# A change to a kernel

A Trainium2 kernel in Tile for eight cores. Each change is traced through the code before it is run; then its result is given, and at the end why.

## The inputs

From the reference program:

~~~python
D_MODEL = 1024
BATCH = 1
SEQ = 1024
DEPTH = 1
CHUNK = 64
MIX_WIDTH = D_MODEL
CONV_WIDTH = MIX_WIDTH // 2
RET_WIDTH = MIX_WIDTH - CONV_WIDTH
RET_HEADS = 4
RET_HEAD_DIM = RET_WIDTH // RET_HEADS
CONV_KERNEL = 31
D_FF = 4 * D_MODEL
ROPE_BASE = 10000.0
EPS = 1e-6
IN_WIDTH = 2 * CONV_WIDTH + 4 * RET_WIDTH
kernel_name = "hybrid_conv_retention_encoder"
_first_inputs = setup_float32
_narrow_inputs = setup_float32
_drawn_inputs = setup_float32
def setup_float32(seed: int = 0) -> dict:
    key = jax.random.key(0)
    ks = jax.random.split(key, 16)
    f32 = jnp.float32
    nrm = lambda k, shape, scale: jax.random.normal(k, shape, f32) * scale
    return {
        "x": nrm(ks[0], (BATCH, SEQ, D_MODEL), 1.0),
        "norm1_g": 1.0 + nrm(ks[1], (DEPTH, D_MODEL), 0.02),
        "w_in": nrm(ks[2], (DEPTH, D_MODEL, IN_WIDTH), D_MODEL ** -0.5),
        "conv_w": nrm(ks[3], (DEPTH, CONV_KERNEL, CONV_WIDTH), CONV_KERNEL ** -0.5),
        "conv_b": nrm(ks[4], (DEPTH, CONV_WIDTH), 0.02),
        "conv_ln_g": 1.0 + nrm(ks[5], (DEPTH, CONV_WIDTH), 0.02),
        "conv_ln_b": nrm(ks[6], (DEPTH, CONV_WIDTH), 0.02),
        "ret_norm_g": 1.0 + nrm(ks[7], (DEPTH, RET_WIDTH), 0.02),
        "w_out": nrm(ks[8], (DEPTH, MIX_WIDTH, D_MODEL), MIX_WIDTH ** -0.5),
        "norm2_g": 1.0 + nrm(ks[9], (DEPTH, D_MODEL), 0.02),
        "w_ff1": nrm(ks[10], (DEPTH, D_MODEL, D_FF), D_MODEL ** -0.5),
        "w_ff2": nrm(ks[11], (DEPTH, D_FF, D_MODEL), D_FF ** -0.5),
        "final_g": 1.0 + nrm(ks[12], (D_MODEL,), 0.02),
    }
def setup_float32(seed=0):
    import zlib
    import numpy as np
    out = dict(_first_inputs(seed))
    spreads = {}
    factors = {'norm1_g': 2.859,
     'conv_b': 15.958,
     'conv_ln_g': 46.488,
     'conv_ln_b': 52.475,
     'ret_norm_g': 20.415,
     'norm2_g': 10.484,
     'final_g': 8.263}
    for name, (base, spread) in spreads.items():
        noise = np.random.default_rng([zlib.crc32(name.encode()), seed]).standard_normal(out[name].shape)
        drawn = base * np.exp(spread * noise) if base else spread * noise
        out[name] = __import__('jax').numpy.asarray(drawn.astype(out[name].dtype))
    for name, factor in factors.items():
        out[name] = (out[name] * factor).astype(out[name].dtype)
    return out
def setup_float32(seed=0):
    out = dict(_narrow_inputs(seed))
    wider = {'conv_ln_g': 4.18, 'conv_ln_b': 3.82, 'ret_norm_g': 3.73, 'final_g': 3.23}
    for name, times in wider.items():
        mean = out[name].mean()
        out[name] = (mean + times * (out[name] - mean)).astype(out[name].dtype)
    return out
def setup_float32(seed=0):
    import zlib
    import numpy as np
    out = dict(_drawn_inputs(seed))
    spreads = {}
    factors = {}
    for name, (base, spread) in spreads.items():
        noise = np.random.default_rng([zlib.crc32(name.encode()), seed]).standard_normal(out[name].shape)
        drawn = base * np.exp(spread * noise) if base else spread * noise
        out[name] = __import__('jax').numpy.asarray(drawn.astype(out[name].dtype))
    for name, factor in factors.items():
        out[name] = (out[name] * factor).astype(out[name].dtype)
    return out
def setup_inputs():
    return {k: jnp.asarray(v).astype(jnp.bfloat16) for k, v in setup_float32(0).items()}
~~~

## The kernel

This version passes the check below. Lines that stand in the diff are not repeated here, as marked.

~~~python
import numpy as np
import ml_dtypes
import concourse.bass as bass
from concourse import mybir
from concourse.libnrt import (
    get_dma_mask_from_physical,
    logical_to_physical_core_id,
    PhysicalAddress,
)
BF = mybir.dt.bfloat16
F32 = mybir.dt.float32
ALU = mybir.AluOpType
ACTF = mybir.ActivationFunctionType
ENG = mybir.EngineType
EPS = 1e-6
S, D, H, HD = 1024, 1024, 4, 128
NT = 31
P = 128
FF_LOC = 2048
def input_shard_spec():
    return {
        "w_ff1": (None, None, "hbm"),
        "w_ff2": (None, "hbm", None),
    }
TA = 128 + 64 + 16 + 24 + 62
TB = 512 + 512 + 256
def _tables():
    pos = np.arange(S, dtype=np.float64)
    inv = 10000.0 ** (-np.arange(0, HD, 2, dtype=np.float64) / HD)
    ang = pos[:, None] * inv[None, :]
    lg = np.log(1.0 - np.exp2(-5.0 - np.arange(H, dtype=np.float64)))
    gq = np.exp(lg[None, :] * (pos[:, None] - 512.0))
    gk = np.exp(-lg[None, :] * (pos[:, None] - 512.0)) * HD ** -0.5
    j = np.arange(P)[:, None]
    i = np.arange(P)[None, :]
    ta = np.zeros((8, P, TA))
    tb = np.zeros((8, P, TB))
    for r in range(8):
        par = r % 2
        blocks = (r, r ^ 1)
        heads = (2 * par, 2 * par + 1)
        cs, sn = [], []
        for gt in (gk, gq):
            for b in blocks:
                rows = slice(b * P, (b + 1) * P)
                for h in heads:
                    cs.append(np.cos(ang[rows]) * gt[rows, h : h + 1])
                    sn.append(np.sin(ang[rows]) * gt[rows, h : h + 1])
        dm = []
        for h in heads:
            same = (j // 64) == (i // 64)
            dm.append(np.where(i >= j, 1.0, np.where(same, np.exp(2.0 * lg[h] * (j - i)), 0.0)))
        tb[r] = np.concatenate(cs + sn + dm, axis=1)
        mask = np.zeros((P, 16))
        for s in range(8):
            mask[:, s] = float(s % 2 == par and s // 2 < r // 2)
        mask[0:32, 8] = float(blocks[0] > 0)
        mask[32:64, 8] = float(blocks[1] > 0)
# ... lines 59 to 65 stand in the diff
        sel = np.zeros((P, 62))
        for a in range(2):
            for t in range(NT):
                sel[t * 4 + 2 * par + a, a * NT + t] = 0.5
        ta[r] = np.concatenate([np.eye(P), np.tile(np.eye(64), (2, 1)), mask, perm, sel], axis=1)
    f = ml_dtypes.bfloat16
    return ta.reshape(8 * P, TA).astype(f), tb.reshape(8 * P, TB).astype(f)
def _peer(arm, rank):
    base = arm.logical - arm.logical % 8
    phys = logical_to_physical_core_id(base + rank, arm.node_id_4, trn_type="TRN2")
    pa = PhysicalAddress.from_phys(phys % 128, node_id=arm.node_id_4)
    mask = get_dma_mask_from_physical(arm.pa.phys, pa.phys)
    return pa, mask
def kernel(tc, ins, outs):
    nc = tc.nc
    out = outs[0]
    V, A, G, T = nc.vector, nc.scalar, nc.gpsimd, nc.tensor
    MUL, ADD, SUB = ALU.mult, ALU.add, ALU.subtract
    groups = [list(range(8))]
    ta_np, tb_np = _tables()
    taba = nc.inline_tensor(ta_np, name="taba")
    tabb = nc.inline_tensor(tb_np, name="tabb")
    pid = nc.partition_id()
    par = pid % 2
    npar = (pid + 1) % 2
    row0 = pid * P
    prow0 = (pid // 2) * 256 + npar * P
    halo0 = ((pid + 7) % 8) * P + 96
    phalo0 = (((pid // 2) * 2 + npar + 7) % 8) * P + 96
    x = ins["x"]
    w_in = ins["w_in"][0]
    def gate(ins_, *after):
        for a in after:
            tc.add_manual_dep(
                ins_.ins,
                a.ins.name,
                mybir.DependencyInfo(mybir.DependencyClass.Sync, mybir.DependencyReason.DATA),
                reason="load after",
            )
    from contextlib import ExitStack
    with ExitStack() as es:
        es.enter_context(nc.allow_low_precision("bf16 matmul operands"))
        wp = es.enter_context(tc.tile_pool(name="wp", bufs=1))
        sp = es.enter_context(tc.tile_pool(name="sp", bufs=1))
        rp = es.enter_context(tc.tile_pool(name="rp", bufs=2))
        pm = es.enter_context(tc.tile_pool(name="pm", bufs=4, space=bass.MemoryType.PSUM))
        pt = es.enter_context(tc.tile_pool(name="pt", bufs=2, space=bass.MemoryType.PSUM))
        pc = es.enter_context(tc.tile_pool(name="pc", bufs=1, space=bass.MemoryType.PSUM))
        def bank(name):
            return pm.tile([P, 512], F32, name=name, tag="mm")
        def tbank(name):
            return pt.tile([P, 8, P], BF, name=name, tag="tp")
# ... lines 118 to 124 stand in the diff
        gat = S_([P, 8, D], "gat")
        es.enter_context(
            tc.manual_schedule(engines={ENG.PE, ENG.Activation, ENG.DVE, ENG.SP})
        )
        ca = S_([P, TA], "ca")
        cb = S_([P, TB], "cb")
# ... lines 131 to 137 stand in the diff
        wg = wp.tile([P, 8, 256], BF, name="wg")
        wag = wp.tile([P, 8, 2, 256], BF, name="wag", tag="wag")
        wo = wp.tile([P, 8, D], BF, name="wo")
        w1 = wp.tile([P, 8, FF_LOC], BF, name="w1")
        w2 = wp.tile([P, 16, D], BF, name="w2")
        ld = nc.sync.dma_start
        ld(out=xo[:, 0], in_=x[0, bass.ds(row0, P), :])
# ... lines 145 to 192 stand in the diff
            sems=7,
        ) as cc:
            s_state, s_c, s_r, s_h, s_f, s_g0, s_g1 = cc.sems
            def to_peer(dst, src, sem):
                for arm in tc.SwitchCoreId(engines=[ENG.Pool], n=128):
                    pa, mask = _peer(arm, (arm.logical % 8) ^ 1)
                    cc.remote_dma(dst, src, remote_sem=sem, pid=pa.pnc, routing_id=pa.rid, dma_engine_mask=mask)
                    cc.wait_inc(sem, mask.bit_count(), acquire=[dst])
            pwm = bank("pwm")
            for _ in range(7):
                T.matmul(pwm[:], zer[:, 0:P], zer[:], start=True, stop=True)
            tp1 = bank("tp1")
            T.matmul(tp1[:, 0:8], n1r[:], ident[0:8, 0:8], start=True, stop=True)
# ... lines 206 to 232 stand in the diff
                    w64[:, ct],
                    r64.unsqueeze(1).to_broadcast([P, NT, 64]),
                    wT[:, ct].unsqueeze(2).to_broadcast([P, NT, 64]),
                    MUL,
                )
            kq = S_([P, 8, P], "kq")
            rot = S_([P, 8, P], "rot")
            tA = S_([P, 8, P], "tA")
            tB = S_([P, 8, P], "tB")
            vb = S_([P, 4, P], "vb")
            def rotary(sl):
                q4 = kq[:, sl].rearrange("p h (t c) -> p h t c", t=2)
                a4 = tA[:, sl].rearrange("p h (t c) -> p h t c", t=2)
                b4 = tB[:, sl].rearrange("p h (t c) -> p h t c", t=2)
                o4 = rot[:, sl].rearrange("p h (t c) -> p h t c", t=2)
                c3, s3 = cosT[:, sl], sinT[:, sl]
                V.tensor_tensor(a4, q4, c3.unsqueeze(2).to_broadcast([P, 4, 2, 64]), MUL)
                V.tensor_tensor(b4[:, :, 0, :], q4[:, :, 1, :], s3, MUL)
                V.tensor_tensor(b4[:, :, 1, :], q4[:, :, 0, :], s3, MUL)
                V.tensor_tensor(o4[:, :, 0, :], a4[:, :, 0, :], b4[:, :, 0, :], SUB)
                V.tensor_tensor(o4[:, :, 1, :], a4[:, :, 1, :], b4[:, :, 1, :], ADD)
            def flat(ap):
                return ap.rearrange("p a c -> p (a c)")
            for b in range(2):
                pkv = bank("pkv")
                for k in range(8):
                    T.matmul(
                        pkv[:],
                        xg[:, k, b * 160 + 32 : b * 160 + 160],
                        wkv[:, k].rearrange("p t c -> p (t c)"),
# ... lines 263 to 285 stand in the diff
                    T.matmul(
                        pq[:, b * 256 : b * 256 + 256],
                        xg[:, k, b * 160 + 32 : b * 160 + 160],
                        wq[:, k, :],
                        start=k == 0,
# ... lines 291 to 297 stand in the diff
            for h in range(2):
                for b in range(2):
                    T.matmul(
                        pT[:, h * P : (h + 1) * P], rot[:, 2 * b + h, :], vb[:, 2 * b + h, :], start=b == 0, stop=b == 1
                    )
            for c in range(4):
                T.matmul(pS[:, c * P : (c + 1) * P], rot[:, c, :], vb[:, c, :], start=True, stop=True)
            st_mine = S_([P, 256], "st_mine")
            A.activation(st_mine[:], pT[:, 0:256], ACTF.Copy)
            inc_s = cc.remote_dma_broadcast_einops(
                sall[:], st_mine[:], remote_sem=s_state, repeat="R p f -> S p R f"
            )
            trig_s = cc.last_trigger
            cc.wait_inc(s_state, inc_s, acquire=[sall[:]])
            for a, base in ((2, 512), (3, 512), (0, 0), (1, 0)):
                off = (par if a % 2 == 0 else npar) * 256 + base
                d = ld(
                    out=wo[:, 2 * a : 2 * a + 2, :],
                    in_=ins["w_out"][0][bass.ds(off, 256), :].rearrange("(k p) c -> p k c", p=P),
                )
                gate(d, trig_s)
            w1s = ins["w_ff1"][0].rearrange("(k p) c -> p k c", p=P)
            w2s = ins["w_ff2"][0].rearrange("(k p) c -> p k c", p=P)
            for f in range(2):
                ld(out=w1[:, :, f * 512 : (f + 1) * 512], in_=w1s[:, :, f * 512 : (f + 1) * 512])
            mI = S_([P, 8, P], "mI")
            G.tensor_tensor(
                mI[:], ident.unsqueeze(1).to_broadcast([P, 8, P]), msk[:, 0:8].unsqueeze(2).to_broadcast([P, 8, P]), MUL
            )
# ... lines 327 to 343 stand in the diff
            qkT = S_([P, 8, P], "qkT")
            for ct in range(2):
                pag = [bank("pga"), bank("pgb")]
                for half in (1, 0):
                    for k in range(8):
                        T.matmul(
                            pag[half][:, 0:320],
                            wag[:, k, half, ct * P : (ct + 1) * P],
                            xg[:, k, :],
                            start=k == 0,
                            stop=k == 7,
                        )
# ... lines 356 to 368 stand in the diff
            for c in range(4):
                T.matmul(psc[:, c * P : (c + 1) * P], qkT[:, c, :], qkT[:, 4 + c, :], start=True, stop=True)
            sm = S_([P, 4, P], "sm")
            V.tensor_tensor(
                sm[:].rearrange("p (b h) c -> p b (h c)", b=2),
                psc[:].rearrange("p (b h c) -> p b (h c)", b=2, c=P),
                flat(dm).unsqueeze(1).to_broadcast([P, 2, 256]),
# ... lines 376 to 385 stand in the diff
                    for i in range(2):
                        jj = t % 2
                        last = T.matmul(
                            pcv[i][64 * jj : 64 * jj + 64, ct, :],
                            w64[64 * i : 64 * i + 64, ct, t, :],
                            h3[64 * i : 64 * i + 64, :, 2 + t : 2 + t + P],
                            start=t < 2,
                            stop=t >= NT - 2,
# ... lines 394 to 408 stand in the diff
                for k in range(8):
                    T.matmul(
                        pg[:, b * 256 : b * 256 + 256],
                        xg[:, k, b * 160 + 32 : b * 160 + 160],
                        wg[:, k, :],
                        start=k == 0,
# ... lines 415 to 421 stand in the diff
                hs = slice(c * P, (c + 1) * P)
                T.matmul(po[:, hs], sm[:, c, :], vb[:, c, :], start=True, stop=False)
# ... lines 424 to 463 stand in the diff
                    for a in range(len(kk)):
                        T.matmul(
                            pw[n][:],
                            src[:, a, :],
                            wo[:, kk[a], n * 512 : (n + 1) * 512],
# ... lines 469 to 508 stand in the diff
            th2 = tbank("th2")
            hT2 = S_([P, 8, P], "hT2")
            for n in range(2):
                ns = slice(n * 512, (n + 1) * 512)
# ... lines 513 to 524 stand in the diff
                d = ld(out=w2[:, 4 * f : 4 * f + 4], in_=w2s[:, 4 * f : 4 * f + 4])
                gate(d, ht_i)
            ld(out=fg[:], in_=ins["final_g"][:].unsqueeze(0).to_broadcast([P, D]))
            for n in range(2):
                ns = slice(n * 512, (n + 1) * 512)
                V.tensor_tensor(x2[:, ns], pw[n][:], xo[:, 0, ns], ADD)
            ss2 = S_([P, 1], "ss2", F32)
            r2 = S_([P, 1], "r2", F32)
            hid = wp.tile([P, 2, 16, P], BF, name="hid", tag="wkv")
            hidv = hid[:].rearrange("p b f c -> p f b c")
            src = (hT2, hpar)
            def relu2(dst, pf):
                rl = rp.tile([P, 512], BF, name="rl")
                A.activation(rl[:], pf[:], ACTF.Relu)
                return rl
            for b in range(2):
                pf = bank("pf")
                for f in range(4):
                    for k in range(8):
                        T.matmul(
                            pf[:, f * P : (f + 1) * P],
                            w1[:, k, f * P : (f + 1) * P],
                            src[b][:, k, :],
                            start=k == 0,
                            stop=k == 7,
                        )
                rl = rp.tile([P, 512], BF, name="rl")
                A.activation(rl[:], pf[:], ACTF.Relu)
                V.tensor_tensor(hid[:, b, 0:4, :].rearrange("p f c -> p (f c)"), rl[:], rl[:], MUL)
                if b == 0:
                    A.activation(junk[:], x2[:], ACTF.Square, scale=1.0 / 32, accum_out=ss2[:])
                    V.tensor_scalar(r2[:], ss2[:], EPS, None, ADD)
                    V.reciprocal(r2[:], r2[:])
            for f in range(4, 16):
                for b in range(2):
                    if f % 4 == 0 and b == 0:
                        pfs = [bank("pf"), bank("pf")]
                    for k in range(8):
                        T.matmul(
                            pfs[b][:, (f % 4) * P : (f % 4 + 1) * P],
                            w1[:, k, f * P : (f + 1) * P],
                            src[b][:, k, :],
                            start=k == 0,
                            stop=k == 7,
                        )
                if f % 4 == 3:
                    for b in range(2):
                        rl = rp.tile([P, 512], BF, name="rl")
                        A.activation(rl[:], pfs[b][:], ACTF.Relu)
                        V.tensor_tensor(
                            hid[:, b, f - 3 : f + 1, :].rearrange("p f c -> p (f c)"), rl[:], rl[:], MUL
                        )
            fsend = S_([P, D], "fsend", tag="mI")
            for n in range(2):
                pp = bank("pp")
                for f in range(16):
                    T.matmul(pp[:], hid[:, 1, f, :], w2[:, f, n * 512 : (n + 1) * 512], start=f == 0, stop=f == 15)
                A.activation(fsend[:, n * 512 : (n + 1) * 512], pp[:], ACTF.Copy)
# ... lines 583 to 601 stand in the diff
            for arm in tc.SwitchCoreId(engines=[ENG.Pool], n=128):
                r = arm.logical % 8
                pa, mask = _peer(arm, 0)
                tot = 0
                if r == 0:
                    base = arm.logical - arm.logical % 8
                    for o in range(8):
                        srcp = logical_to_physical_core_id(base + o, arm.node_id_4, trn_type="TRN2")
                        tot += get_dma_mask_from_physical(srcp % 128, arm.pa.phys).bit_count()
                for n in range(2):
                    cc.remote_dma(
                        gat[:, r, n * 512 : (n + 1) * 512],
                        fin[n][:],
                        remote_sem=(s_g0, s_g1)[n],
                        pid=pa.pnc,
                        routing_id=pa.rid,
                        dma_engine_mask=mask,
                    )
                if r == 0:
                    for n in range(2):
                        cc.wait_inc((s_g0, s_g1)[n], tot, acquire=[gat[:, :, n * 512 : (n + 1) * 512]])
            for n in range(2):
                ld(
                    out=out[0].rearrange("(r p) c -> p r c", p=P)[:, :, n * 512 : (n + 1) * 512],
                    in_=gat[:, :, n * 512 : (n + 1) * 512],
                )
~~~

## The check

Each version is built for the chip and then run in the instruction-level simulator with its race detector on. The run must end, and the outputs must be finite and agree with the reference within bounds. A version can fail by a data race, a semaphore race, a deadlock, NaN or inf, wrong values, a read of memory that it has not written, or a refusal by the build. The simulator fills memory that was never written with NaN and refuses most reads of bytes that still belong to an earlier tile. Tile gives a tile its slot at its first write; tiles of one tag take their slots in the order in which the code first writes them, while other ready work may be reordered; a deadlock over slots is found when the kernel is built.

## Change 1, to the kernel above

~~~diff
--- before.py
+++ after.py
@@ -59,7 +59,7 @@
         mask[:, 9] = par
         mask[:, 10] = 1 - par
         own = [2 * par, 2 * par + 1, 2 - 2 * par, 3 - 2 * par]
-        order = list(range(8)) + [8 + g * 4 + o for g in range(4) for o in own]
+        order = list(range(8)) + [8 + g * 4 + o for g in range(3) for o in own]
         perm = np.zeros((P, 24))
         for c, o in enumerate(order):
             perm[o, c] = 1.0
@@ -118,7 +118,7 @@
         def S_(shape, name, dt=BF, tag=None):
             return sp.tile(shape, dt, name=name, tag=tag or name)
         sall = S_([P, 8, 256], "sall")
-        crecv = S_([P, 2, P], "crecv")
+        crecv = S_([P, 256], "crecv")
         rrecv = S_([P, 2, P], "rrecv")
         hpar = S_([P, 8, P], "hpar")
         fpar = S_([P, D], "fpar")
@@ -131,7 +131,8 @@
         xo = S_([P, 2, D], "xo")
         xh = S_([64, D], "xh")
         n1r = S_([8, P], "n1r")
-        prow = S_([24, P], "prow")
+        prow = S_([20, P], "prow")
+        cbr = S_([1, 256], "cbr")
         cwr = S_([124, P], "cwr")
         wkv = wp.tile([P, 8, 2, 256], BF, name="wkv", tag="wkv")
         wq = wp.tile([P, 8, 256], BF, name="wq")
@@ -145,48 +146,49 @@
         nc.scalar.dma_start(out=ca[:], in_=taba[bass.ds(row0, P), :])
         nc.scalar.dma_start(out=n1r[:], in_=ins["norm1_g"].rearrange("o (a c) -> (o a) c", c=P))
         ld(out=xo[:, 1], in_=x[0, bass.ds(prow0, P), :])
-        nc.scalar.dma_start(out=cwr[:], in_=ins["conv_w"].rearrange("o t (a c) -> (o t a) c", c=P))
         wkv_src = w_in[:, 1536:2560].rearrange("(k p) (t c) -> p k t c", p=P, c=512)
-        for hf in range(2):
+        def wkv_load(hf):
             for t in range(2):
                 ld(out=wkv[:, 4 * hf : 4 * hf + 4, t], in_=wkv_src[:, 4 * hf : 4 * hf + 4, t, bass.ds(par * 256, 256)])
+        wkv_load(0)
+        ld(out=cwr[:], in_=ins["conv_w"].rearrange("o t (a c) -> (o t a) c", c=P))
+        wkv_load(1)
         ld(out=xh[0:32], in_=x[0, bass.ds(halo0, 32), :])
         ld(out=xh[32:64], in_=x[0, bass.ds(phalo0, 32), :])
         ld(out=cb[:], in_=tabb[bass.ds(row0, P), :])
         ld(out=wq[:], in_=w_in[:, 1024:1536].rearrange("(k p) c -> p k c", p=P)[:, :, bass.ds(par * 256, 256)])
         wag_src = w_in[:, 0:1024].rearrange("(k p) (t c) -> p k t c", p=P, c=512)
-        for t in range(2):
+        for t in (1, 0):
             ld(out=wag[:, :, t], in_=wag_src[:, :, t, bass.ds(par * 256, 256)])
-        for k, (nm, n) in enumerate(
-            [("norm2_g", 8), ("conv_b", 4), ("conv_ln_g", 4), ("conv_ln_b", 4), ("ret_norm_g", 4)]
-        ):
-            o = [0, 8, 12, 16, 20][k]
+        ld(out=wg[:], in_=w_in[:, 2560:3072].rearrange("(k p) c -> p k c", p=P)[:, :, bass.ds(par * 256, 256)])
+        for k, (nm, n) in enumerate([("norm2_g", 8), ("conv_ln_g", 4), ("conv_ln_b", 4), ("ret_norm_g", 4)]):
+            o = [0, 8, 12, 16][k]
             ld(out=prow[o : o + n, :], in_=ins[nm].rearrange("o (a c) -> (o a) c", c=P))
-        ld(out=wg[:], in_=w_in[:, 2560:3072].rearrange("(k p) c -> p k c", p=P)[:, :, bass.ds(par * 256, 256)])
+        ld(out=cbr[:], in_=ins["conv_b"][:, bass.ds(par * 256, 256)])
         cosT = cb[:, 0:512].rearrange("p (h c) -> p h c", c=64)
         sinT = cb[:, 512:1024].rearrange("p (h c) -> p h c", c=64)
         dm = cb[:, 1024:1280].rearrange("p (h c) -> p h c", c=P)
         ident = ca[:, 0:128]
         r64 = ca[:, 128:192]
         msk = ca[:, 192:208]
-        perm = ca[0:24, 208:232]
+        perm = ca[0:20, 208:228]
         selw = ca[0:124, 232:294]
         warm = S_([P, 1], "warm", F32)
         V.memset(warm[:], 0.0)
         A.activation(warm[:], warm[:], ACTF.Silu)
         zer = S_([P, 512], "zer")
         V.memset(zer[:], 0.0)
-        onec = S_([P, 1], "onec")
-        V.memset(onec[:], 1.0 / 512)
-        onesf = S_([P, P], "onesf", F32)
-        V.memset(onesf[:], 1.0)
+        ones1 = S_([1, P], "ones1")
+        V.memset(ones1[:], 1.0)
         mh = S_([P, 4], "mh", F32)
         V.memset(mh[:], -0.5)
-        V.memset(gat[:], 0.0)
+        V.memset(gat[:, 0:4], 0.0)
+        G.memset(gat[:, 4:8], 0.0)
         def rsq(dst, src, n=1):
-            p = dst.shape[0]
             G.tensor_scalar(dst, src, EPS, None, ADD)
-            G.tensor_tensor(dst, dst, mh[0:p, 0:n], ALU.pow)
+            G.tensor_tensor(dst, dst, mh[0 : dst.shape[0], 0:n], ALU.pow)
+        def sumsq(junk, src, scale, acc):
+            V.scalar_tensor_tensor(junk, src, scale, src, MUL, MUL, accum_out=acc)
         with tc.collective(
             replica_groups=groups,
             shared_outs=[sall[:], crecv[:], rrecv[:], hpar[:], fpar[:], gat[:]],
@@ -206,27 +208,40 @@
             g1 = S_([P, 8], "g1", F32)
             V.tensor_copy(g1[:], tp1[:, 0:8])
             xg = S_([P, 8, 320], "xg")
-            tx0 = tbank("tx0")
-            for k in range(8):
-                T.transpose(tx0[:, k, :], xo[:, 0, k * P : (k + 1) * P], ident)
-            for q in range(2):
-                ks = slice(4 * q, 4 * q + 4)
-                V.tensor_tensor(xg[:, ks, 32:160], tx0[:, ks, :], g1[:, ks].unsqueeze(2).to_broadcast([P, 4, P]), MUL)
+            xg4 = xg[:].rearrange("p k (b c) -> p k b c", b=2)
+            xs = S_([P, 2, D], "xs")
             ss1 = S_([P, 2], "ss1", F32)
+            r1 = S_([P, 2], "r1", F32)
             junk = S_([P, D], "junk")
+            junkv = S_([P, D], "junkv")
             A.activation(junk[:], xo[:, 0], ACTF.Square, scale=1.0 / 32, accum_out=ss1[:, 0:1])
-            T.matmul(tp1[:, 64:126], cwr[:], selw, start=True, stop=True)
+            rsq(r1[:, 0:1], ss1[:, 0:1])
+            sumsq(junkv[:], xo[:, 1], 1.0 / D, ss1[:, 1:2])
+            rsq(r1[:, 1:2], ss1[:, 1:2])
+            for b in range(2):
+                V.tensor_scalar(xs[:, b], xo[:, b], r1[:, b : b + 1], None, MUL)
+                tx = tbank("tx")
+                for k in range(8):
+                    T.transpose(tx[:, k, :], xs[:, b, k * P : (k + 1) * P], ident)
+                for q in range(2):
+                    ks = slice(4 * q, 4 * q + 4)
+                    if b and q:
+                        for k in range(4, 8):
+                            A.activation(xg4[:, k, b, 32:160], tx[:, k, :], ACTF.Copy, scale=g1[:, k : k + 1])
+                    else:
+                        V.tensor_tensor(
+                            xg4[:, ks, b, 32:160], tx[:, ks, :], g1[:, ks].unsqueeze(2).to_broadcast([P, 4, P]), MUL
+                        )
             mskf = S_([P, 16], "mskf", F32)
             V.tensor_copy(mskf[:], msk)
+            T.matmul(tp1[:, 64:126], cwr[:], selw, start=True, stop=True)
             wT = S_([P, 2, NT], "wT")
             V.tensor_copy(wT[:].rearrange("p a t -> p (a t)"), tp1[:, 64:126])
-            tx1 = tbank("tx1")
-            for k in range(8):
-                T.transpose(tx1[:, k, :], xo[:, 1, k * P : (k + 1) * P], ident)
-            V.tensor_tensor(xg[:, :, 192:320], tx1[:], g1[:].unsqueeze(2).to_broadcast([P, 8, P]), MUL)
-            A.activation(junk[:], xo[:, 1], ACTF.Square, scale=1.0 / 32, accum_out=ss1[:, 1:2])
-            r1 = S_([P, 2], "r1", F32)
-            rsq(r1[:], ss1[:], 2)
+            ssh = S_([64, 1], "ssh", F32)
+            A.activation(junk[0:64, :], xh[:], ACTF.Square, scale=1.0 / 32, accum_out=ssh[:])
+            rh = S_([64, 1], "rh", F32)
+            rsq(rh[:], ssh[:])
+            G.tensor_tensor(rh[:], rh[:], mskf[0:64, 8:9], MUL)
             w64 = S_([P, 2, NT, 64], "w64")
             for ct in range(2):
                 G.tensor_tensor(
@@ -263,23 +278,20 @@
                         start=k == 0,
                         stop=k == 7,
                     )
-                A.activation(flat(kq[:, 2 * b : 2 * b + 2]), pkv[:, 0:256], ACTF.Copy, scale=r1[:, b : b + 1])
-                V.tensor_scalar(flat(vb[:, 2 * b : 2 * b + 2]), pkv[:, 256:512], r1[:, b : b + 1], None, MUL)
+                A.activation(flat(kq[:, 2 * b : 2 * b + 2]), pkv[:, 0:256], ACTF.Copy)
+                V.tensor_copy(flat(vb[:, 2 * b : 2 * b + 2]), pkv[:, 256:512])
             rotary(slice(0, 4))
+            xhs = S_([64, D], "xhs")
+            V.tensor_scalar(xhs[:], xh[:], rh[:], None, MUL)
             th = tbank("th")
             for k in range(8):
-                T.transpose(th[:, k, 0:64], xh[:, k * P : (k + 1) * P], ident[0:64, 0:64])
+                T.transpose(th[:, k, 0:64], xhs[:, k * P : (k + 1) * P], ident[0:64, 0:64])
             V.tensor_tensor(
-                xg[:].rearrange("p k (b c) -> p k b c", b=2)[:, :, :, 0:32],
+                xg4[:, :, :, 0:32],
                 th[:, :, 0:64].rearrange("p k (b c) -> p k b c", b=2),
                 g1[:].unsqueeze(2).unsqueeze(3).to_broadcast([P, 8, 2, 32]),
                 MUL,
             )
-            ssh = S_([64, 1], "ssh", F32)
-            A.activation(junk[0:64, :], xh[:], ACTF.Square, scale=1.0 / 32, accum_out=ssh[:])
-            rh = S_([64, 1], "rh", F32)
-            rsq(rh[:], ssh[:])
-            G.tensor_tensor(rh[:], rh[:], mskf[0:64, 8:9], MUL)
             pq = bank("pq")
             for b in range(2):
                 for k in range(8):
@@ -291,7 +303,7 @@
                         stop=k == 7,
                     )
                 A.activation(
-                    flat(kq[:, 4 + 2 * b : 6 + 2 * b]), pq[:, b * 256 : b * 256 + 256], ACTF.Copy, scale=r1[:, b : b + 1]
+                    flat(kq[:, 4 + 2 * b : 6 + 2 * b]), pq[:, b * 256 : b * 256 + 256], ACTF.Copy
                 )
             pS = bank("pS")
             pT = bank("pT")
@@ -327,17 +339,6 @@
             rotary(slice(4, 8))
             sS = S_([P, 512], "sS")
             A.activation(sS[:], pS[:], ACTF.Copy)
-            dg = S_([P, 2, P], "dg", F32)
-            dgh = S_([64, 64], "dgh", F32)
-            for b in range(2):
-                V.tensor_scalar(dg[:, b], ident, r1[:, b : b + 1], None, MUL)
-            V.tensor_scalar(dgh[:], ident[0:64, 0:64], rh[:], None, MUL)
-            pr = bank("pr")
-            pr3 = pr[:, 0:320].rearrange("p (b c) -> p b c", b=2)
-            T.matmul(pr3[:, :, 32:160], onesf[:], dg[:], start=True, stop=True)
-            T.matmul(pr3[:, :, 0:32], onesf[0:64, :], dgh[:].rearrange("p (b c) -> p b c", b=2), start=True, stop=True)
-            rbc = S_([P, 320], "rbc", F32)
-            A.activation(rbc[:], pr[:, 0:320], ACTF.Copy)
             hT = S_([P, 2, 320], "hT")
             pcv = [pc.tile([P, 2, 256], F32, name=f"pcv{i}") for i in range(2)]
             tqk = tbank("tqk")
@@ -356,13 +357,9 @@
                 if ct == 0:
                     for h in range(8):
                         T.transpose(tqk[:, h, :], rot[:, h, :], ident)
-                gg = rp.tile([P, 320], BF, name="gg")
-                aa = rp.tile([P, 320], BF, name="aa")
                 tg = rp.tile([P, 320], BF, name="tg")
-                V.tensor_tensor(gg[:], pag[1][:, 0:320], rbc[:], MUL)
-                A.activation(tg[:], gg[:], ACTF.Tanh, scale=0.5)
-                V.tensor_tensor(aa[:], pag[0][:, 0:320], rbc[:], MUL)
-                V.scalar_tensor_tensor(hT[:, ct, :], tg[:], 1.0, aa[:], ADD, MUL)
+                A.activation(tg[:], pag[1][:, 0:320], ACTF.Tanh, scale=0.5)
+                V.scalar_tensor_tensor(hT[:, ct, :], tg[:], 1.0, pag[0][:, 0:320], ADD, MUL)
                 if ct == 0:
                     A.activation(flat(qkT[:]), flat(tqk[:]), ACTF.Copy)
             psc = bank("psc")
@@ -376,10 +373,10 @@
                 MUL,
             )
             tpar = bank("tpar")
-            T.matmul(tpar[:, 0:24], prow[:], perm, start=True, stop=True)
-            parc = S_([P, 24], "parc", F32)
-            V.tensor_copy(parc[:], tpar[:, 0:24])
-            g2, cb_, lng, lnb, rg = (parc[:, a:b] for a, b in ((0, 8), (8, 12), (12, 16), (16, 20), (20, 24)))
+            T.matmul(tpar[:, 0:20], prow[:], perm, start=True, stop=True)
+            parc = S_([P, 20], "parc", F32)
+            V.tensor_copy(parc[:], tpar[:, 0:20])
+            g2, lng, lnb, rg = (parc[:, a:b] for a, b in ((0, 8), (8, 12), (12, 16), (16, 20)))
             def taps(ct):
                 h3 = hT[:, ct].rearrange("p (b c) -> p b c", b=2)
                 for t in range(NT):
@@ -394,15 +391,6 @@
                             skip_group_check=True,
                         )
                 return last
-            taps(0)
-            pst0 = bank("pst0")
-            for r in range(8):
-                T.matmul(pst0[:, 0:256], mI[:, r, :], sall[:, r, :], start=r == 0, stop=r == 7)
-            st0 = S_([P, 2, 256], "st0")
-            for b in range(2):
-                V.scalar_tensor_tensor(
-                    st0[:, b], sS[:, 256 - b * 256 : 512 - b * 256], mskf[:, 9 + b : 10 + b], pst0[:, 0:256], MUL, ADD
-                )
             pg = bank("pg")
             gs = S_([P, 4, P], "gs")
             for b in range(2):
@@ -415,7 +403,15 @@
                         stop=k == 7,
                     )
                 A.activation(
-                    flat(gs[:, 2 * b : 2 * b + 2]), pg[:, b * 256 : b * 256 + 256], ACTF.Silu, scale=r1[:, b : b + 1]
+                    flat(gs[:, 2 * b : 2 * b + 2]), pg[:, b * 256 : b * 256 + 256], ACTF.Silu
+                )
+            pst0 = bank("pst0")
+            for r in range(8):
+                T.matmul(pst0[:, 0:256], mI[:, r, :], sall[:, r, :], start=r == 0, stop=r == 7)
+            st0 = S_([P, 2, 256], "st0")
+            for b in range(2):
+                V.scalar_tensor_tensor(
+                    st0[:, b], sS[:, 256 - b * 256 : 512 - b * 256], mskf[:, 9 + b : 10 + b], pst0[:, 0:256], MUL, ADD
                 )
             po = bank("po")
             for c in (2, 3, 0, 1):
@@ -424,40 +420,56 @@
                 T.matmul(po[:, hs], qkT[:, 4 + c, :], st0[:, c // 2, (c % 2) * P : (c % 2 + 1) * P], start=False, stop=True)
             sso = S_([P, 4], "sso", F32)
             for c in range(4):
-                A.activation(
-                    junk[:, 0:P], po[:, c * P : (c + 1) * P], ACTF.Square, scale=HD ** -0.5, accum_out=sso[:, c : c + 1]
-                )
+                pc_ = po[:, c * P : (c + 1) * P]
+                A.activation(junk[:, 0:P], pc_, ACTF.Square, scale=HD ** -0.5, accum_out=sso[:, c : c + 1])
             ro = S_([P, 4], "ro", F32)
             rsq(ro[:], sso[:], 4)
-            last_tap = taps(1)
+            taps(0)
+            taps(1)
             yr = S_([P, 4, P], "yr")
             for c in (2, 3, 0, 1):
                 V.scalar_tensor_tensor(yr[:, c, :], po[:, c * P : (c + 1) * P], ro[:, c : c + 1], gs[:, c, :], MUL, MUL)
             ty = tbank("ty")
             for c in (2, 3, 0, 1):
                 T.transpose(ty[:, c, :], yr[:, c, :], ident)
+            rsend = S_([P, 2, P], "rsend")
+            rown = S_([P, 2, P], "rown")
+            V.tensor_tensor(rsend[:], ty[:, 2:4, :], rg[:, 0:2].unsqueeze(2).to_broadcast([P, 2, P]), MUL)
+            to_peer(rrecv[:], rsend[:], s_r)
+            V.tensor_tensor(rown[:], ty[:, 0:2, :], rg[:, 0:2].unsqueeze(2).to_broadcast([P, 2, P]), MUL)
+            pcs = bank("pcs")
+            T.matmul(
+                pcs[:].rearrange("p (b c) -> p b c", b=2),
+                ones1[:],
+                cbr[:].unsqueeze(1).to_broadcast([1, 2, 256]),
+                start=True,
+                stop=False,
+                skip_group_check=True,
+            )
             cpar = S_([P, 2, 512], "cpar")
             A.activation(cpar[:, 0, :], pcv[0][:].rearrange("p a c -> p (a c)"), ACTF.Copy)
-            V.tensor_copy(cpar[:, 1, :], pcv[1][:].rearrange("p a c -> p (a c)"))
-            pcs = bank("pcs")
-            for i in range(2):
-                T.matmul(pcs[64 * i : 64 * i + 64, :], r64, cpar[:, i, :], start=True, stop=True, skip_group_check=True)
-            pcs4 = pcs[:].rearrange("p (a b c) -> p a b c", a=2, b=2)
-            csend = S_([P, 2, P], "csend")
-            cown = S_([P, 2, P], "cown")
-            A.activation(csend[:, 0], pcs4[:, 0, 1], ACTF.Identity, bias=cb_[:, 0:1])
-            V.tensor_scalar(csend[:, 1], pcs4[:, 1, 1], cb_[:, 1:2], None, ADD)
-            to_peer(crecv[:], csend[:], s_c)
-            A.activation(cown[:, 0], pcs4[:, 0, 0], ACTF.Identity, bias=cb_[:, 0:1])
-            V.tensor_scalar(cown[:, 1], pcs4[:, 1, 0], cb_[:, 1:2], None, ADD)
-            rsend = S_([P, 2, P], "rsend")
-            rown = S_([P, 2, P], "rown")
-            rs_i = V.tensor_tensor(rsend[:], ty[:, 2:4, :], rg[:, 0:2].unsqueeze(2).to_broadcast([P, 2, P]), MUL)
-            to_peer(rrecv[:], rsend[:], s_r)
+            cp_i = V.tensor_copy(cpar[:, 1, :], pcv[1][:].rearrange("p a c -> p (a c)"))
             for f in range(2, 4):
                 d = ld(out=w1[:, :, f * 512 : (f + 1) * 512], in_=w1s[:, :, f * 512 : (f + 1) * 512])
-                gate(d, rs_i)
-            V.tensor_tensor(rown[:], ty[:, 0:2, :], rg[:, 0:2].unsqueeze(2).to_broadcast([P, 2, P]), MUL)
+                gate(d, cp_i)
+            for b in (1, 0):
+                for ct in range(2):
+                    for i in range(2):
+                        o = b * 256 + ct * P + i * 64
+                        T.matmul(
+                            pcs[:, o : o + 64],
+                            cpar[:, i, ct * 256 + b * P : ct * 256 + b * P + P],
+                            r64,
+                            start=False,
+                            stop=True,
+                            skip_group_check=True,
+                        )
+            csend = S_([P, 256], "csend")
+            A.activation(csend[:], pcs[:, 256:512], ACTF.Copy)
+            to_peer(crecv[:], csend[:], s_c)
+            bst = S_([P, 2, 6], "bst", F32)
+            mv = S_([P, 2], "mv", F32)
+            V.bn_stats(bst[:, 0], pcs[:, 0:256])
             pw = [bank("pw0"), bank("pw1")]
             def wout(src, kk, start, stop):
                 for n in range(2):
@@ -469,40 +481,22 @@
                             start=start and a == 0,
                             stop=stop and a == len(kk) - 1,
                         )
-            csq = S_([P, 4, P], "csq")
-            V.tensor_tensor(csq[:, 0:2], cown[:], cown[:], MUL)
             wout(rown, (4, 5), True, False)
-            pst = bank("pst")
-            V.tensor_tensor(csq[:, 2:4], crecv[:], crecv[:], MUL)
-            for q in range(2):
-                for ct in range(4):
-                    src = csq[:, ct, :] if q else (cown[:, ct, :] if ct < 2 else crecv[:, ct - 2, :])
-                    T.matmul(pst[:, q : q + 1], src, onec[:], start=ct == 0, stop=ct == 3)
             wout(rrecv, (6, 7), False, False)
-            mom = S_([P, 4], "mom", F32)
-            V.tensor_copy(mom[:, 0:2], pst[:, 0:2])
-            V.tensor_tensor(mom[:, 2:3], mom[:, 0:1], mom[:, 0:1], MUL)
-            V.tensor_tensor(mom[:, 3:4], mom[:, 1:2], mom[:, 2:3], SUB)
-            V.tensor_scalar(mom[:, 3:4], mom[:, 3:4], 0.0, None, ALU.max)
+            V.bn_stats(bst[:, 1], crecv[:])
+            V.bn_aggr(mv[:], bst[:].rearrange("p a c -> p (a c)"))
             lrs = S_([P, 1], "lrs", F32)
-            rsq(lrs[:], mom[:, 3:4])
-            dl = S_([P, 2, P], "dl", F32)
-            V.tensor_scalar(dl[:, 0, :], ident, lrs[:], None, MUL)
-            V.tensor_scalar(dl[:, 1, :], dl[:, 0, :], mom[:, 0:1], None, MUL)
-            pl = bank("pl")
-            T.matmul(pl[:, 0:256], onesf[:], flat(dl[:]), start=True, stop=True)
-            zc = S_([P, 4, P], "zc", F32)
-            zb = S_([P, 4, P], "zb")
+            rsq(lrs[:], mv[:, 1:2])
+            zc = S_([P, 4, P], "zc")
+            V.tensor_scalar(flat(zc[:, 0:2]), pcs[:, 0:256], mv[:, 0:1], lrs[:], SUB, MUL)
+            V.tensor_scalar(flat(zc[:, 2:4]), crecv[:], mv[:, 0:1], lrs[:], SUB, MUL)
+            tz = tbank("tz")
             yTc = S_([P, 4, P], "yTc")
-            for hf in range(2):
-                hs = slice(2 * hf, 2 * hf + 2)
-                src = crecv if hf else cown
-                V.tensor_tensor(zc[:, hs], src[:], pl[:, 0:P].unsqueeze(1).to_broadcast([P, 2, P]), MUL)
-                V.tensor_tensor(zb[:, hs], zc[:, hs], pl[:, P : 2 * P].unsqueeze(1).to_broadcast([P, 2, P]), SUB)
-                for ct in range(2 * hf, 2 * hf + 2):
-                    A.activation(
-                        yTc[:, ct, :], zb[:, ct, :], ACTF.Silu, scale=lng[:, ct : ct + 1], bias=lnb[:, ct : ct + 1]
-                    )
+            for ct in range(4):
+                T.transpose(tz[:, ct, :], zc[:, ct, :], ident)
+                A.activation(
+                    yTc[:, ct, :], tz[:, ct, :], ACTF.Silu, scale=lng[:, ct : ct + 1], bias=lnb[:, ct : ct + 1]
+                )
             wout(yTc, (0, 1, 2, 3), False, True)
             x2b = S_([P, D], "x2b", tag="tA")
             x2 = S_([P, D], "x2", F32)
@@ -513,12 +507,16 @@
                 V.tensor_tensor(x2b[:, ns], pw[n][:], xo[:, 0, ns], ADD)
                 for k in range(4 * n, 4 * n + 4):
                     T.transpose(th2[:, k, :], x2b[:, k * P : (k + 1) * P], ident)
+            for n in range(2):
+                nv = 4 if n == 0 else 2
                 ht_i = V.tensor_tensor(
-                    hT2[:, 4 * n : 4 * n + 4, :],
-                    th2[:, 4 * n : 4 * n + 4, :],
-                    g2[:, 4 * n : 4 * n + 4].unsqueeze(2).to_broadcast([P, 4, P]),
+                    hT2[:, 4 * n : 4 * n + nv, :],
+                    th2[:, 4 * n : 4 * n + nv, :],
+                    g2[:, 4 * n : 4 * n + nv].unsqueeze(2).to_broadcast([P, nv, P]),
                     MUL,
                 )
+            for k in (6, 7):
+                A.activation(hT2[:, k, :], th2[:, k, :], ACTF.Copy, scale=g2[:, k : k + 1])
             to_peer(hpar[:], hT2[:], s_h)
             fg = S_([P, D], "fg")
             for f in range(4):
@@ -583,19 +581,21 @@
             to_peer(fpar[:], fsend[:], s_f)
             yp = wp.tile([P, 2, D], F32, name="yp", tag="wag")
             y, pre = yp[:, 0], yp[:, 1]
-            ss3 = S_([P, 2], "ss3", F32)
+            ss3 = S_([P, 3], "ss3", F32)
             V.scalar_tensor_tensor(pre, fpar[:], r2[:], x2[:], MUL, ADD)
-            for n in range(2):
-                ns = slice(n * 512, (n + 1) * 512)
+            for c, (n0, nn) in enumerate(((0, 512), (512, 256), (768, 256))):
+                ns = slice(n0, n0 + nn)
                 pp = bank("pp")
                 for f in range(16):
-                    T.matmul(pp[:], hid[:, 0, f, :], w2[:, f, ns], start=f == 0, stop=f == 15)
-                V.scalar_tensor_tensor(y[:, ns], pp[:], r2[:], pre[:, ns], MUL, ADD)
-                A.activation(junk[:, ns], y[:, ns], ACTF.Square, scale=1.0 / 32, accum_out=ss3[:, n : n + 1])
+                    T.matmul(pp[:, 0:nn], hid[:, 0, f, :], w2[:, f, ns], start=f == 0, stop=f == 15)
+                V.scalar_tensor_tensor(y[:, ns], pp[:, 0:nn], r2[:], pre[:, ns], MUL, ADD)
+                A.activation(junk[:, ns], y[:, ns], ACTF.Square, scale=1.0 / 32, accum_out=ss3[:, c : c + 1])
                 V.tensor_tensor(y[:, ns], y[:, ns], fg[:, ns], MUL)
+            e3 = S_([P, 1], "e3", F32)
             r3 = S_([P, 1], "r3", F32)
-            G.tensor_tensor(r3[:], ss3[:, 0:1], ss3[:, 1:2], ADD)
-            rsq(r3[:], r3[:])
+            V.scalar_tensor_tensor(e3[:], ss3[:, 0:1], EPS, ss3[:, 1:2], ADD, ADD)
+            G.tensor_tensor(r3[:], ss3[:, 2:3], e3[:], ADD)
+            G.tensor_tensor(r3[:], r3[:], mh[:, 0:1], ALU.pow)
             fin = [S_([P, 512], f"fin{n}", tag=("zer", "sm")[n]) for n in range(2)]
             V.tensor_scalar(fin[0][:], y[:, 0:512], r3[:], None, MUL)
             A.activation(fin[1][:], y[:, 512:1024], ACTF.Copy, scale=r3[:])
~~~

### Trace

1. Inventory, in diff order.
   - `order` shrinks to 8+12=20; `perm` becomes `ca[0:20, 208:228]`; `prow` becomes [20,P].
   - `crecv` becomes [P,256]; `cbr` [1,256] is new.
   - Loads are reordered: `cwr` moves to SP, `wag` runs t=1 then 0, and `wg` comes earlier.
   - `onec` and `onesf` go; `ones1` comes; the `gat` memset is split over V and G.
   - x is normalised before the transpose (`xs`, `junkv`, `sumsq`, `tx`, `xhs`), so later `r1` scales and `rbc` go.
   - The gate is fed from PSUM; `pg` moves ahead of `pst0`; both `taps` follow `sso`.
   - Retention is sent first (`s_r`), then conv (`s_c`); `pcs` is computed position-major with the bias by matmul.
   - LayerNorm uses `bn_stats`/`bn_aggr`, then `tz`.
   - `hT2` is split over V and A; the final columns run in three pieces with `ss3` [P,3] and `e3`.

2. Parameter columns. `prow` rows are 0-7 norm2, 8-11 conv_ln_g, 12-15 conv_ln_b, 16-19 ret_norm. `order` gives 8+g*4+o for g=0..2, so the last row is at most 19. For par=1, column 8 selects row 10, which is conv_ln_g chunk 2, the core's own first chunk. The slices (0,8),(8,12),(12,16),(16,20) match. The table keeps 24 columns, so `selw` at 232 does not move.

3. Removed names: does any reader survive? `onec` was read for `pst`, `onesf` for `pr` and `pl`, `cb_` for `csend`/`cown`, `rs_i` by a gate. All those lines are deleted; the gate now takes `cp_i`, assigned just above it.

4. Input scaling. For b=0 ACT fills `ss1[:,0:1]`; for b=1 `sumsq` computes (x/D)*x with `accum_out`, whose sum is the mean square. Both reach `rsq` on G: one [P,1] column with `mh[0:P,0:1]`. `xs` is therefore written before its transposes. Question: is the accumulator of this form a sum? The Trainium skill does not state it for this instruction; a sum is the ordinary meaning and nothing printed contradicts it.

5. `xg` coverage. `xg4[:,k,b,32:160]` covers columns 32-159 and 192-319. For b=1 the first half is written by V and k=4..7 by ACT, so all eight k are filled. The halo columns 0:32 come from `th`, built from `xhs`=xh*rh. `rh` needs `mskf`, whose copy now precedes it. Every byte read by `pkv`, `pq`, `pg` and `pag` has a writer. ACT and V both read `tx` in one bank; Tile serialises two engines on one bank within a tile.

6. Dropped scales. K, V, Q, the gate and the conv all read `xg`, now already carrying r, and each removed `scale=r1` or `rbc` is a single application. `hT` = (tanh(g/2)+1)*a with 0.5 in `selw`, as sigmoid needs. Its `scalar_tensor_tensor` has `tg` in SBUF and one PSUM input, which is legal.

7. Conv sum. `ones1` [1,128] by `cbr` broadcast [1,2,256] with `start=True` writes all 512 columns, setting every bit. The eight following matmuls have `start=False`, so they add. First trip b=1,ct=0,i=0: o=256, lhsT `cpar[:,0,128:256]`, rhs `r64`, which adds partitions c and 64+c, the two tap parities. Last trip b=0,ct=1,i=1: o=192, lhsT `cpar[:,1,256:384]`. Channel is ct*128+i*64+c, matching `conv_b[par*256:]`. The PSUM page of the Trainium skill says a matmul without `first_mm` accumulates where the bit is set; no later matmul in `pcs` starts a group, so the bias survives.

8. Taps. `start=t<2` clears bits for one 64-partition half. With `taps(0)` finished before `taps(1)`, the ct=1 start clears only the bits of completed ct=0 sums, not data. `cpar` copies follow both.

9. PSUM slots for tag `mm`, four banks. After `pga/pgb` twice: psc, tpar, pg, pst0 fill four. `po` takes the slot of psc (freed by `sm`), `pcs` that of tpar (freed by `parc`), pw0 and pw1 those of pg (freed by `gs`) and pst0 (freed by `st0`). Live then: pcs, pw0 and pw1, with po already freed by `yr`. The next `pf` needs po, freed by `yr`, or pcs, freed by `zc`; both stand earlier on V. The second `pf` takes the other. Tag `tp` runs tx, tx, th, tqk, ty, tz, th2 with at most two live. No cycle over slots is found.

10. Exchange order. Could s_r before s_c hang? Each core sends `rsend`, then waits s_r, then sends `csend`, then waits s_c. `rsend` depends on `ro`, `yr`, `ty`, none of which needs `crecv`; `csend` depends on `pcs`, none of it on `rrecv`. PE reaches `wout(rrecv)` only after the `pcs` matmuls, and V reaches `bn_stats(crecv)` after `cp_i`. Both partners progress. Each receive is waited with its own semaphore and `acquire=[dst]`; sizes 256 to 256 agree.

11. LayerNorm. `bst` [P,2,6], two chunks of 256, aggregated from 12 values to (mean, variance). `lrs`=(var+EPS)^-0.5. `zc` subtracts the mean and multiplies; both pointer scalars are fp32, as the shared dtype register requires. Own channels occupy ct 0,1 and peer ones 2,3, the order in `own` and in the `wo` loads. `tz` puts channels on partitions for `lng`/`lnb`. ACT reading `tz` between PE writes is again one tile, serialised.

12. `gat`: V covers 0:4 and G 4:8, all eight, before `tc.collective` lists it in `shared_outs`, so remote writes start after entry. The `w1` gate on `cp_i` holds nothing queued earlier on SP; `cp_i` needs only already queued loads.

13. Tail. `hT2` k=0..3, 4..5 by V, 6, 7 by ACT: eight written before `to_peer(hpar)`. Final pieces 512+256+256 cover 1024; `e3`=ss0+EPS+ss1, r3=ss2+e3, one epsilon, then pow -0.5. `fin` keeps tags zer and sm. Space: `xs`, `junkv`, `xhs` and `cbr` add about 8.5 KiB, against removal of `rbc`, `dg`, `dl`, `csq`, `zb`, `gg`, `aa` and half of `zc`, about the same amount.

14. Weighing. The riskiest new access is the accumulation in `pcs`, closed by the single `start=True` matmul over the whole bank; second is the unconfirmed `accum_out` form. No certain fault was met, so the forecast is that the version will pass.

Verdict before the run: it passes the check (chance of passing: 82 in 100).

### Result

The version passed the check.

## Why change 1 passed

A near version read memory that it had not written, or went out of bounds:

~~~text
concourse.bass_interp.WorkerFailure: Worker process crashed during simulation: 1 (exit code 1), 2 (exit code 1), 3 (exit code 1), 4 (exit code 1), 5 (exit code 1), 6 (exit code 1), 7 (exit code 1), 8 (exit code 1)
Worker 1 raised RuntimeError: Attempt to read data for psum tensor pcv0_335 (id: 11) accessed memory that's partially uninitialized
(The other workers' errors are in this exception's `raised`, and on stderr.)
~~~

From that version to this one:

~~~diff
--- before.py
+++ after.py
@@ -426,4 +426,5 @@
             rsq(ro[:], sso[:], 4)
             taps(0)
+            taps(1)
             yr = S_([P, 4, P], "yr")
             for c in (2, 3, 0, 1):
~~~

The conv accumulators are the place where a lost line shows at once. `pcv[i]` is a `[P, 2, 256]` fp32 tile: one 2 KiB bank whose middle index is `ct`. Each call of `taps(ct)` writes only `pcv[i][64 * jj : 64 * jj + 64, ct, :]`. The first half comes from `taps(0)` and the second only from `taps(1)`.

The change deletes the old `taps(0)` and `last_tap = taps(1)` and issues both calls after `rsq(ro[:], sso[:], 4)`. The evacuation then reads the whole tile: `A.activation(cpar[:, 0, :], pcv[0][:].rearrange("p a c -> p (a c)"), ACTF.Copy)` for `pcv[0]`, and `cp_i` for `pcv[1]`.

The near version differs by one line, the missing `taps(1)`. Columns 256 to 511 of both tiles then have no writer. Its message names psum tensor `pcv0_335` and "partially uninitialized", which fits; the `cpar[:, 0, :]` copy is the likely reader, as the message names only the tensor.

The rule comes from the stated check and the message: a read of PSUM bytes that no instruction wrote is refused. In this version each tap parity covers its 64 partitions for both `ct` values, so all 512 columns are written. The `ct=1` starts clear bits of finished `ct=0` sums but leave the data, as the Trainium skill's PSUM page says.

On a chip. No chip run of this version is shown, and a pass in the simulator leaves that open.

The trace in hindsight. The forecast was right. Step 8 carries the deciding fact, "`cpar` copies follow both", but never says that each call fills only half of `pcv`, and step 14 ranks `pcs` as riskiest instead.

Step 9 is right in "psc, tpar, pg, pst0 fill four": `tpar` is a `bank`, tag `mm`. After those four, po follows psc and `pcs` follows tpar. No cycle results.

Step 10 is false in "then waits s_r, then sends `csend`": `cc.wait_inc` here declares a count and holds later accesses of `rrecv`; it does not itself hold the send of `csend`.

Step 12 is false in "`cp_i` needs only already queued loads": V's order puts it behind `yr`, hence `st0` and `sall`, which arrives by `s_state`.

The pass settles step 4's doubt about `accum_out` in the simulator.

To carry over. When a change moves or merges calls that each write one slice of an accumulator tile, count the slices written against the slices that the evacuating copy reads, and check that every call still stands before that copy.
